# Seven-product scheme extended to part of the FFN down projection, with smaller trims in the delta-rule solve, query norms, first loads and last stores

A Trainium2 kernel in Tile, reviewed for correctness before it was run.

## The reference

~~~python
import jax, jax.numpy as jnp
from jax import lax
import numpy as np
D_MODEL = 1024
BATCH = 1
SEQ = 1024
DEPTH = 1
PLE_DIM = 256
BRANCH_WIDTH = D_MODEL // 2
N_BRANCH = 3
FOX_HEAD_DIM = 64
FOX_HEADS = BRANCH_WIDTH // FOX_HEAD_DIM
FOX_WIDTH = FOX_HEADS * FOX_HEAD_DIM
FOX_BLOCK = 128
SC_WIDTH = BRANCH_WIDTH
SC_KERNEL = 3
DN_HEAD_DIM = 128
DN_HEADS = BRANCH_WIDTH // DN_HEAD_DIM
DN_WIDTH = DN_HEADS * DN_HEAD_DIM
DN_CONV = 4
DN_CHUNK = 64
D_FF = 128 * ((8 * D_MODEL // 3 + 127) // 128)
FFN_CONV = 3
EPS = 1e-6
IN_SIZES = (3 * FOX_WIDTH, FOX_HEADS, 3 * SC_WIDTH, 3 * DN_WIDTH, DN_HEADS, DN_HEADS, DN_WIDTH, N_BRANCH * D_MODEL)
IN_WIDTH = sum(IN_SIZES)
kernel_name = 'hybrid_fox_shortconv_gdn_parallel_block'
def split_cols(t, sizes):
    offs = []
    acc = 0
    for s in sizes[:-1]:
        acc += s
        offs.append(acc)
    return jnp.split(t, offs, axis=-1)
def rmsnorm(x, gain):
    xf = x.astype(jnp.float32)
    y = xf * lax.rsqrt(jnp.mean(xf * xf, axis=-1, keepdims=True) + EPS)
    return (y * gain.astype(jnp.float32)).astype(x.dtype)
def l2norm(x):
    xf = x.astype(jnp.float32)
    return xf * lax.rsqrt(jnp.sum(xf * xf, axis=-1, keepdims=True) + EPS)
def causal_dwconv(x, w):
    k_width, chans = w.shape
    return lax.conv_general_dilated(x, w[:, None, :].astype(x.dtype), window_strides=(1,),
                                    padding=[(k_width - 1, 0)],
                                    dimension_numbers=('NWC', 'WIO', 'NWC'),
                                    feature_group_count=chans)
def forgetting_attention(q, k, v, f_logit, b_f, q_gain, k_gain):
    seq = q.shape[1]
    dh = q.shape[-1]
    q = rmsnorm(q, q_gain).transpose(0, 2, 1, 3)
    k = rmsnorm(k, k_gain).transpose(0, 2, 1, 3)
    v = v.transpose(0, 2, 1, 3)
    log_f = jax.nn.log_sigmoid(f_logit.astype(jnp.float32) + b_f.astype(jnp.float32))
    cum_f = jnp.cumsum(log_f, axis=1).transpose(0, 2, 1)
    scale = dh ** -0.5
    outs = []
    for start in range(0, seq, FOX_BLOCK):
        end = start + FOX_BLOCK
        s = jnp.einsum('bhqd,bhkd->bhqk', q[:, :, start:end], k[:, :, :end],
                       preferred_element_type=jnp.float32) * scale
        s = s + cum_f[:, :, start:end, None] - cum_f[:, :, None, :end]
        causal = jnp.arange(start, end)[:, None] >= jnp.arange(end)[None, :]
        s = jnp.where(causal, s, -jnp.inf)
        pr = jax.nn.softmax(s, axis=-1).astype(v.dtype)
        outs.append(jnp.einsum('bhqk,bhkd->bqhd', pr, v[:, :, :end]))
    return jnp.concatenate(outs, axis=1)
def gated_delta_rule(q, k, v, g, beta):
    bsz, seq, heads, dk = q.shape
    dv = v.shape[-1]
    c = DN_CHUNK
    n_chunks = seq // c
    def to_chunks(t):
        return t.astype(jnp.float32).reshape(bsz, n_chunks, c, heads, -1).transpose(1, 0, 3, 2, 4)
    qc = to_chunks(q) * dk ** -0.5
    kc = to_chunks(k)
    vc = to_chunks(v)
    gc = to_chunks(g[..., None])[..., 0]
    bc = to_chunks(beta[..., None])[..., 0]
    gcum = jnp.cumsum(gc, axis=-1)
    incl = jnp.tril(jnp.ones((c, c), dtype=bool))
    strict = jnp.tril(jnp.ones((c, c), dtype=bool), k=-1)
    decay = jnp.exp(jnp.where(incl, gcum[..., :, None] - gcum[..., None, :], -jnp.inf))
    kb = kc * bc[..., None]
    a_mat = jnp.where(strict, jnp.einsum('nbhid,nbhjd->nbhij', kb, kc) * decay, 0.0) \
        + jnp.eye(c, dtype=jnp.float32)
    rhs = jnp.concatenate([vc * bc[..., None], kb * jnp.exp(gcum)[..., None]], axis=-1)
    sol = lax.linalg.triangular_solve(a_mat, rhs, left_side=True, lower=True, unit_diagonal=True)
    u_val, k_cum = sol[..., :dv], sol[..., dv:]
    qk = jnp.where(incl, jnp.einsum('nbhid,nbhjd->nbhij', qc, kc) * decay, 0.0)
    q_dec = qc * jnp.exp(gcum)[..., None]
    k_dec = kc * jnp.exp(gcum[..., -1:] - gcum)[..., None]
    g_tot = jnp.exp(gcum[..., -1])
    def step(state, xs):
        u_i, kcum_i, qk_i, qdec_i, kdec_i, gtot_i = xs
        v_new = u_i - jnp.einsum('bhck,bhkv->bhcv', kcum_i, state)
        out = jnp.einsum('bhck,bhkv->bhcv', qdec_i, state) + jnp.einsum('bhij,bhjv->bhiv', qk_i, v_new)
        state = state * gtot_i[..., None, None] + jnp.einsum('bhck,bhcv->bhkv', kdec_i, v_new)
        return state, out
    state0 = jnp.zeros((bsz, heads, dk, dv), jnp.float32)
    _, out = lax.scan(step, state0, (u_val, k_cum, qk, q_dec, k_dec, g_tot))
    return out.transpose(1, 0, 3, 2, 4).reshape(bsz, seq, heads, dv)
def hybrid_layer(x, p_i, g_mix, w_in, b_fox_f, fox_q_gain, fox_k_gain, sc_conv_w, dn_conv_w,
                 dn_a_log, dn_dt_bias, dn_norm_gain, w_branch, w_o, g_ffn, w_up, ffn_conv_w,
                 w_down, g_ple, w_ple_gate, w_ple):
    bsz, seq, _ = x.shape
    h = rmsnorm(x, g_mix)
    proj = h @ w_in
    fox_qkv, fox_f, sc_bcv, dn_qkv, dn_b, dn_a, dn_z, br_gate = split_cols(proj, IN_SIZES)
    fq, fk, fv = [t.reshape(bsz, seq, FOX_HEADS, FOX_HEAD_DIM) for t in jnp.split(fox_qkv, 3, axis=-1)]
    y_fox = forgetting_attention(fq, fk, fv, fox_f, b_fox_f, fox_q_gain, fox_k_gain)
    y_fox = y_fox.reshape(bsz, seq, FOX_WIDTH)
    sb, sc, sv = jnp.split(sc_bcv, 3, axis=-1)
    y_sc = sb * causal_dwconv(sc * sv, sc_conv_w)
    dn_qkv = jax.nn.silu(causal_dwconv(dn_qkv, dn_conv_w))
    dq, dk_, dv_ = [t.reshape(bsz, seq, DN_HEADS, DN_HEAD_DIM) for t in jnp.split(dn_qkv, 3, axis=-1)]
    beta = jax.nn.sigmoid(dn_b.astype(jnp.float32))
    g = -jnp.exp(dn_a_log.astype(jnp.float32)) * jax.nn.softplus(dn_a.astype(jnp.float32) + dn_dt_bias.astype(jnp.float32))
    o_dn = gated_delta_rule(l2norm(dq), l2norm(dk_), dv_, g, beta).astype(x.dtype)
    z = dn_z.reshape(bsz, seq, DN_HEADS, DN_HEAD_DIM)
    y_dn = (rmsnorm(o_dn, dn_norm_gain) * jax.nn.silu(z)).reshape(bsz, seq, DN_WIDTH)
    ys = jnp.stack([y_fox, y_sc, y_dn], axis=2)
    gates = jax.nn.sigmoid(br_gate).reshape(bsz, seq, N_BRANCH, D_MODEL)
    merged = jnp.sum(jnp.einsum('bsnc,ncd->bsnd', ys, w_branch) * gates, axis=2)
    x = x + merged @ w_o
    u = causal_dwconv(rmsnorm(x, g_ffn) @ w_up, ffn_conv_w)
    u_gate, u_val = jnp.split(u, 2, axis=-1)
    x = x + (jax.nn.silu(u_gate) * u_val) @ w_down
    x = x + jax.nn.sigmoid(rmsnorm(x, g_ple) @ w_ple_gate) * (p_i.astype(x.dtype) @ w_ple)
    return x
def setup_inputs(seed: int = 0) -> dict:
    key = jax.random.key(seed)
    ks = jax.random.split(key, 24)
    f32 = jnp.float32
    def nrm(k, shape, scale):
        return jax.random.normal(k, shape, f32) * scale
    def gain(k, shape):
        return 1.0 + 0.02 * jax.random.normal(k, shape, f32)
    x = nrm(ks[0], (BATCH, SEQ, D_MODEL), 1.0)
    p = nrm(ks[1], (DEPTH, BATCH, SEQ, PLE_DIM), 1.0)
    g_mix = gain(ks[2], (DEPTH, D_MODEL))
    w_in = nrm(ks[3], (DEPTH, D_MODEL, IN_WIDTH), D_MODEL ** -0.5)
    b_fox_f = jnp.linspace(1.0, 5.0, FOX_HEADS, dtype=f32)[None, :] + nrm(ks[4], (DEPTH, FOX_HEADS), 0.1)
    fox_q_gain = gain(ks[5], (DEPTH, FOX_HEAD_DIM))
    fox_k_gain = gain(ks[6], (DEPTH, FOX_HEAD_DIM))
    sc_conv_w = nrm(ks[7], (DEPTH, SC_KERNEL, SC_WIDTH), SC_KERNEL ** -0.5)
    dn_conv_w = nrm(ks[8], (DEPTH, DN_CONV, 3 * DN_WIDTH), DN_CONV ** -0.5)
    dn_a_log = jnp.log(jax.random.uniform(ks[9], (DEPTH, DN_HEADS), f32, 1.0, 16.0))
    dt = jnp.exp(jax.random.uniform(ks[10], (DEPTH, DN_HEADS), f32, float(np.log(1e-3)), float(np.log(1e-1))))
    dn_dt_bias = dt + jnp.log(-jnp.expm1(-dt))
    dn_norm_gain = gain(ks[11], (DEPTH, DN_HEAD_DIM))
    w_branch = nrm(ks[12], (DEPTH, N_BRANCH, BRANCH_WIDTH, D_MODEL), BRANCH_WIDTH ** -0.5)
    w_o = nrm(ks[13], (DEPTH, D_MODEL, D_MODEL), D_MODEL ** -0.5)
    g_ffn = gain(ks[14], (DEPTH, D_MODEL))
    w_up = nrm(ks[15], (DEPTH, D_MODEL, 2 * D_FF), D_MODEL ** -0.5)
    ffn_conv_w = nrm(ks[16], (DEPTH, FFN_CONV, 2 * D_FF), FFN_CONV ** -0.5)
    w_down = nrm(ks[17], (DEPTH, D_FF, D_MODEL), D_FF ** -0.5)
    g_ple = gain(ks[18], (DEPTH, D_MODEL))
    w_ple_gate = nrm(ks[19], (DEPTH, D_MODEL, D_MODEL), D_MODEL ** -0.5)
    w_ple = nrm(ks[20], (DEPTH, PLE_DIM, D_MODEL), PLE_DIM ** -0.5)
    return {'x': x, 'p': p, 'g_mix': g_mix, 'w_in': w_in, 'b_fox_f': b_fox_f,
            'fox_q_gain': fox_q_gain, 'fox_k_gain': fox_k_gain, 'sc_conv_w': sc_conv_w,
            'dn_conv_w': dn_conv_w, 'dn_a_log': dn_a_log, 'dn_dt_bias': dn_dt_bias,
            'dn_norm_gain': dn_norm_gain, 'w_branch': w_branch, 'w_o': w_o, 'g_ffn': g_ffn,
            'w_up': w_up, 'ffn_conv_w': ffn_conv_w, 'w_down': w_down, 'g_ple': g_ple,
            'w_ple_gate': w_ple_gate, 'w_ple': w_ple}
def reference(x, p, g_mix, w_in, b_fox_f, fox_q_gain, fox_k_gain, sc_conv_w, dn_conv_w,
              dn_a_log, dn_dt_bias, dn_norm_gain, w_branch, w_o, g_ffn, w_up, ffn_conv_w,
              w_down, g_ple, w_ple_gate, w_ple):
    for i in range(DEPTH):
        x = hybrid_layer(x, p[i], g_mix[i], w_in[i], b_fox_f[i], fox_q_gain[i], fox_k_gain[i],
                         sc_conv_w[i], dn_conv_w[i], dn_a_log[i], dn_dt_bias[i], dn_norm_gain[i],
                         w_branch[i], w_o[i], g_ffn[i], w_up[i], ffn_conv_w[i], w_down[i],
                         g_ple[i], w_ple_gate[i], w_ple[i])
    return x
_drawn_inputs = setup_inputs
def setup_inputs(seed=0):
    import zlib
    import numpy as np
    out = dict(_drawn_inputs(seed))
    spreads = {}
    factors = {'g_mix': 2.813,
     'fox_q_gain': 101.24,
     'fox_k_gain': 108.907,
     'dn_norm_gain': 30.253,
     'g_ffn': 13.897,
     'g_ple': 200.0,
     'w_ple_gate': 22.896,
     'p': 8.0,
     'w_ple': 8.0}
    for name, (base, spread) in spreads.items():
        noise = np.random.default_rng([zlib.crc32(name.encode()), seed]).standard_normal(out[name].shape)
        drawn = base * np.exp(spread * noise) if base else spread * noise
        out[name] = __import__('jax').numpy.asarray(drawn.astype(out[name].dtype))
    for name, factor in factors.items():
        out[name] = (out[name] * factor).astype(out[name].dtype)
    return out
~~~

## The kernel before

This version passed the check below.

Parts that the change does not touch are left out, as marked.

~~~python
from contextlib import ExitStack, contextmanager, nullcontext
import concourse.bass as bass
import concourse.tile as tile
from concourse import mybir
from concourse._compat import with_exitstack
F32 = mybir.dt.float32
F32R = mybir.dt.float32r
AF = mybir.ActivationFunctionType
ALU = mybir.AluOpType
AX = mybir.AxisListType
P = 128
T = 1024
D = 1024
KT = D // P
NF = 22
EPS = 1e-6
BIG = 1e30
LOG2E = 1.4426950408889634
LN2_HI, LN2_LO = 0.693145751953125, 1.4286068203094172e-6
ROUND = 1.5 * 2**23
KEPT = (2, 3)
GROUPS = [KEPT, (0, 1, 4, 5), (6, 7, 8, 9), (10, 11, 12, 13), (14, 15, 16, 17), (18, 19, 20, 21)]
TC_ARGS = dict(schedule_with_timeline_sim=True)
LAG, NDVE, WPOOL = 5, 1, 1
WR, WO, SUMS, SUBS = 2, 5, "gvgv", "vvvvvvg"
PLAIN = 2
MM, PQ, SM1, SM2 = 2, 2, 2, 4
PLAN = {"start": "krr", "tail": "rr", "ahead": "r", "recursion": "rrrrrrrr", "solve": "rrrr",
        "steps": ["rr", "r", "r", "r", "r", "r", "r", ""],
        "fox": [["", "", "", "v"],
                ["k", "v", "", ""],
                ["", "", "", "r"],
                ["", "v", "", ""],
                ["kr", "", "q", "v"],
                ["", "", "q", "r"],
                ["", "", "", "q"],
                ["k", "q", "r", ""]]}
NB = (slice(0, 512), slice(512, 1024))
C_G1, C_G2, C_G3, C_QG, C_KG, C_SC, C_DN, C_NG, C_FF = 0, 8, 16, 24, 25, 26, 38, 86, 87
NCOL = C_FF + 132
U_FQ, U_FK, U_FV, U_SB, U_SC, U_SV, U_DN, U_Z, U_GT = 0, 4, 8, 12, 16, 20, 24, 36, 40
@with_exitstack
def hybrid_block(ctx: ExitStack, tc: tile.TileContext, I, out, dbg=None):
    nc = tc.nc
    dbg = dbg or {}
    V, S, G, Q = nc.vector, nc.scalar, nc.gpsimd, nc.sync
# ... lines 47 to 50 left out
    cp = ctx.enter_context(tc.tile_pool(name="cp", bufs=1))
    wp = ctx.enter_context(tc.tile_pool(name="wp", bufs=2))
    xp = ctx.enter_context(tc.tile_pool(name="xp", bufs=16))
    dr = ctx.enter_context(tc.tile_pool(name="dr", bufs=1, space=bass.MemoryType.DRAM))
    scopes, homes = [], {}
    @contextmanager
    def phase(name, psum=None, **roles):
        with ExitStack() as es:
            def pool(n, **k):
                return es.enter_context(tc.tile_pool(name=n, bufs=1, reuse_waits="tile", **k))
            sb = pool(name)
            ps = pool(name + "p", space=bass.MemoryType.PSUM) if psum else None
            old = dict(homes)
            homes.update({r: (sb, n) for r, n in roles.items()})
            homes.update({r: (ps, n) for r, n in (psum or {}).items()})
            scopes.append(sb)
            yield
            scopes.pop()
            homes.clear()
            homes.update(old)
    def pt(tag, bufs, w=512, dt=F32):
        pool, n = homes.setdefault(tag, (scopes[-1], bufs))
        return pool.tile([P, w], dt, tag=tag, name=nm(tag), bufs=n)
    def bank(role):
        pool, n = homes[role]
        return pool.tile([P, 512], F32, tag=role, name=nm(role), bufs=n)
    def mmb():
        return bank("mm")
    def smb():
        return bank("sm")
    def evb():
        return bank("ev")
    def tmp(role="tmp", dt=F32, w=512):
        return pt(role if role in homes else "tmp", 0, 516, dt)[:, 0:w]
    def small(n):
        return cp.tile([P, 8], F32, tag="small", name=nm("small"), bufs=24)[:, 0:n]
    def const(shape, dt, name):
        return cp.tile(shape, dt, tag=name, name=name)
    S.preload_act_table_set("natural_log_exp_and_others")
    cst = const([P, 7, P], F32, "cst")
    cols = const([P, NCOL], F32, "cols")
    rows = const([P, 16], F32, "rows")
    Q.dma_start(cols, I["cols"])
    ident, Uf, maskI, maskS, caus, bdf, off32 = (cst[:, i, :] for i in range(7))
    ones_r = const([P, P], F32R, "ones_r")
    def col(i):
        return cols[:, i : i + 1]
    pe = [None]
    def mm(o, l, r, start, stop, more=False):
        pe[0] = nc.tensor.matmul(o, lhsT=l, rhs=r, start=start, stop=stop, skip_group_check=more)
    def split(h, l, x, eng=None):
        S.activation(h, x, AF.Copy)
        (eng or V).tensor_tensor(out=l, in0=x, in1=h.bitcast(F32), op=ALU.subtract)
    weng = [G if WPOOL else V]
    def wraw(src, n=1024):
        wr = wp.tile([P, 1024], F32, tag="wr", name=nm("wr"), bufs=WR)
        Q.dma_start(wr[:, :n], src)
        return wr
    def wsplit(x, eng):
        m = x.shape[-1]
        w = wp.tile([P, 1024], F32R, tag="wo", name=nm("wo"), bufs=WO)
        h, l = w[:, 0:m], w[:, 512 : 512 + m]
        split(h, l, x, eng)
        return h, l
    def wload(src, n=1024, eng=None):
        wr = wraw(src, n)
        return [wsplit(wr[:, c : min(c + 512, n)], eng or weng[0]) for c in range(0, n, 512)]
    def step(ps, w, j, x, nb, first, last):
        h, l = x
        wh, wl = w[j // 4]
        sl = slice(j % 4 * P, j % 4 * P + P)
        mm(ps, wh[:, sl], h[:, NB[nb]], first, False)
        mm(ps, wh[:, sl], l[:, NB[nb]], False, False)
        mm(ps, wl[:, sl], h[:, NB[nb]], False, last)
    def dense(w, kts, mov, evac, koff=0):
        for nb in range(2):
# ... lines 127 to 129 left out
            evac(nb, ps)
    def product(ps, w, xs, more=False):
        wh, wl = w
        for j, x in enumerate(xs):
            sl = slice(j * P, j * P + P)
            h, l = x[:, 0:512], x[:, 512:1024]
            mm(ps, wh[:, sl], h, j == 0 and not more, False, more)
            mm(ps, wh[:, sl], l, False, False, more)
            mm(ps, wl[:, sl], h, False, j == len(xs) - 1, more)
    def operand(x, new):
        o = new()
        split(o[:, 0:512], o[:, 512:1024], x)
        return o
    def moving_sums(b1, b2, new, eng):
        x11, x12, x21, x22 = b1[:, NB[0]], b1[:, NB[1]], b2[:, NB[0]], b2[:, NB[1]]
        t3, t2, t4 = (pt("u", 4) for _ in range(3))
        for e, o, x, y in zip(eng, (t3, x12, t2, t4), (x22, x12, x22, x21), (x12, x11, x12, t2)):
            (G if e == "g" else V).tensor_tensor(out=o, in0=x, in1=y, op=ALU.subtract)
        return {6: operand(t2, new), 5: operand(x12, new), 7: operand(t3, new), 4: operand(t4, new)}
    def wpair(src):
        w = pt("wq", 3, 1024)
        return w, Q.dma_start(w, src).ins
    def stationary(a, b, m):
        a11, a12, a21, a22 = a[:, 0:m], a[:, m : 2 * m], b[:, 0:m], b[:, m : 2 * m]
        s1, s2, s3, s4 = (pt("ws", 3)[:, 0:m] for _ in range(4))
        for e, o, x, y, op in zip(SUMS, (s1, s2, s3, s4), (a21, s1, a11, a12), (a22, a11, a21, s2), (ALU.add,) + (ALU.subtract,) * 3):
            (G if e == "g" else V).tensor_tensor(out=o, in0=x, in1=y, op=op)
        return {k: lambda x=x, e=e: wsplit(x, G if e == "g" else V)
                for k, x, e in zip((1, 4, 2, 6, 3, 7, 5), (a11, a22, a12, s2, s4, s3, s1), SUBS)}
    def seven(pairs, xs):
        old = None
        for new in [*pairs, None]:
            if new:
                w, (c11, c12, c21, c22), done = new()
                a, b, c = mmb(), mmb(), mmb()
                s1, u2, v = pt("u", 4), pt("u", 4), pt("u", 4)
                product(a, w[1](), xs[1])
                S.activation(s1, a, AF.Copy)
            if old:
                oa, ob, ou2, ow, o12, o21, odone = old
                product(oa, ow[3](), xs[3], True)
                S.activation(o12, oa, AF.Copy)
            if new:
                product(c, w[2](), xs[2])
                V.tensor_tensor(out=c11, in0=c, in1=s1, op=ALU.add)
            if old:
                product(ob, ow[4](), xs[4], True)
                V.tensor_tensor(out=o21, in0=ob, in1=ou2, op=ALU.add)
                odone()
            if new:
                product(a, w[6](), xs[6], True)
                S.activation(u2, a, AF.Copy)
                product(b, w[7](), xs[7])
                product(a, w[5](), xs[5], True)
                S.activation(v, a, AF.Copy)
                V.tensor_tensor(out=c22, in0=b, in1=v, op=ALU.add)
                old = a, b, u2, w, c12, c21, done
    def plain(ws, xs, outs):
        ps = [mmb() for _ in range(4)]
        for k in range(8):
            kt, half = k // 2, k % 2
            for m in range(2):
                wh, wl = ws[2 * m + half]
                sl = slice(kt * P, kt * P + P)
                for nb in range(2):
                    x = xs[half, nb][kt]
                    h, l, o = x[:, 0:512], x[:, 512:1024], ps[2 * m + nb]
                    mm(o, wh[:, sl], h, k == 0, False)
                    mm(o, wh[:, sl], l, False, False)
                    mm(o, wl[:, sl], h, False, k == 7)
        for o, p in zip(outs, ps):
            S.activation(o, p, AF.Copy)
    def rsqrt(ps, scale, neg=False, t=None):
        w = ps.shape[-1]
        y = tmp("y") if w == 512 else small(w)
        if t is None:
            t = tmp("t") if w == 512 else small(w)
        S.activation(t, ps, AF.Ln, scale=scale)
        S.activation(y, t, AF.Exp, scale=-0.5)
        S.activation(t, y, AF.Square)
        V.scalar_tensor_tensor(out=t, in0=t, scalar=(0.5 if neg else -0.5) * scale, in1=ps, op0=ALU.mult, op1=ALU.mult)
        return t, y
    def newton(o, t, y, neg=False):
        V.scalar_tensor_tensor(out=o, in0=t, scalar=-1.5 if neg else 1.5, in1=y, op0=ALU.add, op1=ALU.mult)
    def norm_operand(kt, x, c):
        h, l = (xp.tile([P, T], F32R, tag="xg", name=nm("xg")) for _ in range(2))
        for nb in range(2):
            S.activation(h[:, NB[nb]], x[:, NB[nb]], AF.Copy, scale=col(c + kt))
            V.scalar_tensor_tensor(out=l[:, NB[nb]], in0=x[:, NB[nb]], scalar=col(c + kt),
                                   in1=h.bitcast(F32)[:, NB[nb]], op0=ALU.mult, op1=ALU.subtract)
        return h, l
    def sumsq(acc, x, first, eng=(G, G)):
        for nb in range(2):
            sq = acc[nb] if first else tmp("sq")
            last = S.activation(sq, x[:, NB[nb]], AF.Square).ins
            if not first:
                eng[nb].tensor_tensor(out=acc[nb], in0=acc[nb], in1=sq, op=ALU.add)
        return last
    def make_rstd(acc, between=None):
        r = cp.tile([P, T], F32, tag="rs", name=nm("rs"))
        parts = []
        for nb in range(2):
            h, l = tmp("h", F32R), tmp("l", F32R)
            S.activation(h, acc[nb], AF.Copy)
            V.scalar_tensor_tensor(out=l, in0=acc[nb], scalar=D * EPS / P, in1=h.bitcast(F32),
                                   op0=ALU.add, op1=ALU.subtract)
            parts.append((h, l))
        after = between() if between else None
        for nb in range(2):
            h, l = parts[nb]
            ps = smb()
            with tc.issue_after(after) if after else nullcontext():
                mm(ps, ones_r, h, True, False)
                mm(ps, ones_r, l, False, True)
            newton(r[:, NB[nb]], *rsqrt(ps, 1.0 / D))
        return r
    ydr = [[dr.tile([P, T], F32, tag=f"y{b}{j}", name=f"y{b}{j}") for j in range(4)] for b in range(3)]
    ydn = dr.tile([P, 4, T], F32, tag="ydn", name="ydn")
    qdr = dr.tile([P, 4, T], F32, tag="qdr", name="qdr")
    kdr = dr.tile([P, 4, T], F32, tag="kdr", name="kdr")
    cdr = dr.tile([12, T], F32, tag="cdr", name="cdr")
    vdr = dr.tile([P, 4, T], F32, tag="vdr", name="vdr")
    x2dr, pdr = ([dr.tile([P, T], F32, tag=f"{n}{k}", name=f"{n}{k}") for k in range(8)] for n in ("x2d", "pd"))
    adr = [dr.tile([P, T], F32, tag=f"ad{f}", name=f"ad{f}") for f in range(NF)]
    gall = const([P, 12, 8], F32, "gall")
    Gc = gall[:, 8:12, :]
    beta, eG, eGt, kdx, nbe, ssq_q = (const([P, 4, 8], F32, n) for n in
                                          ("beta", "eG", "eGt", "kdx", "nbe", "ssqq"))
    bd_r = const([P, P], F32R, "bd_r")
    U_r = const([P, P], F32R, "U_r")
    early, xg = {}, []
    spare = {"r": [*range(U_SB, U_DN), *range(U_Z, U_GT)] + [U_GT + 8 * b + dt for b in (0, 2) for dt in range(8)]}
    def first_norm():
        ones_f = pt("ones_f", 1, P)
        V.memset(ones_f, 1.0)
        V.tensor_copy(ones_r, ones_f)
        wsr, wsp = pt("wsr", 1, P), pt("wsp", 1, 256, F32R)
        pair = wsp.rearrange("p (k t c) -> p k t c", t=2, c=16)
        Q.dma_start(wsr, I["wsm"])
        S.activation(pair[:, :, 0], wsr.rearrange("p (k c) -> p k c", c=16), AF.Copy)
        V.tensor_tensor(out=pair[:, :, 1], in0=wsr.rearrange("p (k c) -> p k c", c=16),
                        in1=pair[:, :, 0].bitcast(F32), op=ALU.subtract)
        acc = [pt("acc", 2) for _ in range(2)]
        xr = [pt("xr", 8, T) for _ in range(KT)]
        few, pq, pr_ = ([bank(r) for _ in range(2)] for r in ("sm", "mm", "sm"))
        for kt in range(KT):
            Q.dma_start(xr[kt], I["xT"][kt])
            xg.append(norm_operand(kt, xr[kt], C_G1))
            if kt == 0:
                wq = wload(I["win"][U_FQ], eng=V)
            if kt == 2:
                wr, _, _, evac = raw_tile(spare["r"].pop(0), V)
            if kt:
                sumsq(acc, xr[kt - 1], kt == 1, (V, V))
        sumsq(acc, xr[KT - 1], False, (V, V))
        for kt in range(KT):
            for nb in range(2):
                h, l = xg[kt]
                for n, x in ((32, h), (16, l)) if kt == 0 else ((16, l), (32, h)):
                    mm(few[nb][:n], wsp[:, kt * 32 : kt * 32 + n], x[:, NB[nb]], kt == 0 and n == 32,
                       kt == KT - 1 and n == 32)
            for w, ps in ((wq, pq), (wr, pr_)):
                for nb in range(2):
                    step(ps[nb], w, kt, xg[kt], nb, kt == 0, kt == KT - 1)
        for nb in range(2):
            evac(nb, pr_[nb])
        Q.dma_start(cst, I["cst"])
        Q.dma_start(rows, I["rows"])
        V.tensor_copy(bd_r, bdf)
        V.tensor_copy(U_r, Uf)
        early[U_FQ] = pq
        rs = make_rstd(acc)
        w, _, _, evac = raw_tile(spare["r"].pop(0))
        for nb in range(2):
            ps = bank("sm")
            for kt in range(KT):
                step(ps, w, kt, xg[kt], nb, kt == 0, kt == KT - 1)
            evac(nb, ps)
        return rs, few
    def exp32(x):
# ... lines 310 to 312 left out
        V.tensor_scalar(out=n, in0=x, scalar1=LOG2E, scalar2=ROUND, op0=ALU.mult, op1=ALU.add)
        V.tensor_scalar(out=n, in0=n, scalar1=-ROUND, scalar2=None, op0=ALU.add)
        V.tensor_scalar(out=k, in0=n, scalar1=127.0, scalar2=None, op0=ALU.add)
        V.tensor_scalar(out=k, in0=k, scalar1=23, scalar2=None, op0=ALU.logical_shift_left)
        V.scalar_tensor_tensor(out=r, in0=n, scalar=-LN2_HI, in1=x, op0=ALU.mult, op1=ALU.add)
        V.scalar_tensor_tensor(out=r, in0=n, scalar=-LN2_LO, in1=r, op0=ALU.mult, op1=ALU.add)
        V.tensor_scalar(out=x, in0=r, scalar1=1.0 / 5040, scalar2=None, op0=ALU.mult)
        for c in (720, 120, 24, 6, 2, 1):
            V.scalar_tensor_tensor(out=x, in0=x, scalar=1.0 / c, in1=r, op0=ALU.add, op1=ALU.mult)
# ... lines 322 to 403 left out
    def conv_in(nb, prev, k):
# ... lines 405 to 409 left out
        return cv
    def conv_out(cv, c0, k):
        o = tmp("o")
        S.activation(o, cv[:, 0:512], AF.Copy, scale=col(c0))
# ... lines 414 to 418 left out
    def raw_tile(u, eng=None):
        raw[u] = dr.tile([P, T], F32, tag=f"r{u}", name=f"r{u}")
# ... lines 421 to 552 left out
    eb = [P, 4, P]
    def chunk(t):
        return t.rearrange("p (h i) -> p h i", i=P)
    def hs(h):
        return slice(h * P, h * P + P)
    def dump():
# ... lines 559 to 598 left out
    def dn_solve():
        A, TT = (pt(n, 1, 4096).rearrange("p (x j) -> p x j", j=P) for n in ("A", "TT"))
        for c in range(8):
            G.memset(TT[:, 4 * c : 4 * c + 4, :], 0.0)
        for c in range(8):
            _, ee = decay(c, maskS, ALU.max, -1.0)
            kc = pt("kc", 4)
            Q.dma_start(chunk(kc), kdr[:, :, hs(c)])
            ps = smb()
            for h in range(4):
                mm(ps[:, hs(h)], kc[:, hs(h)], kc[:, hs(h)], True, True)
            for h in range(4):
                V.scalar_tensor_tensor(out=A[:, 4 * c + h, :], in0=ps[:, hs(h)], scalar=beta[:, h, c : c + 1],
                                       in1=ee[:, hs(h)], op0=ALU.mult, op1=ALU.mult)
        LA, TL = pt("LA", 1, 1024), pt("TL", 1, 1024)
        L3 = LA.rearrange("p (j r) -> p j r", r=32)
        for b in range(4):
            p = slice(32 * b, 32 * b + 32)
            V.transpose(out=L3[p], in_=A[p, :, p].rearrange("p x j -> p j x"))
        V.memset(TL, 0.0)
        V.memset(TL[:, 0:1024:33], 1.0)
        TL = TL.rearrange("p (r c) -> p r c", c=32)
        for r in range(1, 32):
            pv = pt("pr", 1, 1024)[:, 0 : r * r].rearrange("p (c j) -> p c j", j=r)
            V.tensor_tensor(out=pv, in0=TL[:, 0:r, 0:r].rearrange("p j c -> p c j"),
                            in1=L3[:, 0:r, r].unsqueeze(1).to_broadcast([P, r, r]), op=ALU.mult)
            V.tensor_reduce(out=TL[:, r, 0:r], in_=pv, axis=AX.X, op=ALU.add, negate=True)
        for b in range(4):
            p = slice(32 * b, 32 * b + 32)
            V.transpose(out=TT[p, :, p].rearrange("p x c -> p c x"), in_=TL[p].rearrange("p r c -> p c r"))
        filler(PLAN["recursion"], 0)
        Ac, Tc = ([x[:, 4 * c : 4 * c + 4, :] for c in range(8)] for x in (A, TT))
        Xs, ws, w2s = [], {}, {}
        def to64(c):
            Xt = pt("X", 8)
            G.memset(Xt, 0.0)
            for b in range(4):
                p = slice(32 * b, 32 * b + 32)
                V.transpose(out=chunk(Xt)[p, :, p], in_=Tc[c][p, :, p])
            Xs.append(Xt)
            A1 = pt("A1", 1)
            G.tensor_tensor(out=chunk(A1), in0=Ac[c], in1=cbc(off32), op=ALU.mult)
            pw = smb()
            for h in range(4):
                mm(pw[:, hs(h)], A1[:, hs(h)], Xt[:, hs(h)], True, True)
            ws[c] = pt("sw", 2)
            S.activation(ws[c], pw, AF.Copy)
        def add64(c):
            px, pt_ = smb(), smb()
            for h in range(4):
                mm(px[:, hs(h)], Tc[c][:, h, :], ws[c][:, hs(h)], True, True)
            for h in range(4):
                mm(pt_[:, hs(h)], ws[c][:, hs(h)], Tc[c][:, h, :], True, True)
            V.tensor_tensor(out=Xs[c], in0=Xs[c], in1=px, op=ALU.subtract)
            V.tensor_tensor(out=Tc[c], in0=Tc[c], in1=chunk(pt_), op=ALU.subtract)
        def to128(c):
            p2 = smb()
            for h in range(4):
                mm(p2[0:64, h * 64 : h * 64 + 64], Ac[c][64:128, h, 0:64], chunk(Xs[c])[64:128, h, 64:128], True, True)
            w2s[c] = pt("w2", 2, 256)
            S.activation(w2s[c][0:64], p2[0:64, 0:256], AF.Copy)
        def add128(c):
            p3 = smb()
            for h in range(4):
                f = slice(h * 64, h * 64 + 64)
                mm(p3[0:64, f], Tc[c][0:64, h, 0:64], w2s[c][0:64, f], True, True)
            S.activation(chunk(Xs[c])[0:64, :, 64:128], p3[0:64, 0:256].rearrange("p (h c) -> p h c", c=64),
                         AF.Copy, scale=-1.0)
        for k in range(11):
            for i, f in enumerate((to64, add64, to128, add128)):
                if 0 <= k - i < 8:
                    f(k - i)
        return Xs
    def dn_prep(c):
        kc, qc, vc = pt("ks", 2), pt("qc", 2), pt("vc", 2)
        for t, d in ((kc, kdr), (qc, qdr), (vc, vdr)):
            Q.dma_start(chunk(t), d[:, :, hs(c)])
        kdt, bv, pd, qe = (pt(t, 2) for t in ("kdt", "bv", "pd", "qe"))
        pk_ = evb()
        for h in range(4):
            nc.tensor.transpose(pk_[:, hs(h)], kc[:, hs(h)], ident)
        V.tensor_tensor(out=chunk(kdt), in0=chunk(pk_), in1=bc(kdx, c), op=ALU.mult)
        pv_ = evb()
        for h in range(4):
            nc.tensor.transpose(pv_[:, hs(h)], vc[:, hs(h)], ident)
        V.tensor_tensor(out=chunk(bv), in0=chunk(pv_), in1=bc(beta, c), op=ALU.mult)
        S.activation(qe, qc, AF.Square)
        pq_ = evb()
        for h in range(4):
            mm(pq_[:, h : h + 1], qe[:, hs(h)], Uf[:, 127:128], True, True)
        V.tensor_copy(ssq_q[:, :, c], pq_[:, 0:4])
        gb, et = decay(c, maskI, ALU.min, 1.0)
        S.activation(qe, gb, AF.Exp)
        G.tensor_tensor(out=qe, in0=qe, in1=qc, op=ALU.mult)
        ps = evb()
        for h in range(4):
            mm(ps[:, hs(h)], kc[:, hs(h)], qc[:, hs(h)], True, True)
        V.tensor_tensor(out=pd, in0=ps, in1=et, op=ALU.mult)
        return kc, kdt, bv, pd, qe
    def dn_state(c, Sst, X, kc, kdt, bv, pd, qe):
        w = bv
        if c:
            w = pt("w", 1)
            pa = smb()
            for h in range(4):
                mm(pa[:, hs(h)], kc[:, hs(h)], Sst[:, hs(h)], True, True)
            for h in range(4):
                V.scalar_tensor_tensor(out=w[:, hs(h)], in0=pa[:, hs(h)], scalar=nbe[:, h, c : c + 1],
                                       in1=bv[:, hs(h)], op0=ALU.mult, op1=ALU.add)
        pvn = smb()
        for h in range(4):
            mm(pvn[:, hs(h)], X[:, hs(h)], w[:, hs(h)], True, True)
        vn = pt("vn", 2)
        S.activation(vn, pvn, AF.Copy)
        if c == 7:
            return vn, None
        pst_ = smb()
        for h in range(4):
            mm(pst_[:, hs(h)], kdt[:, hs(h)], vn[:, hs(h)], True, True)
        Sn = pt("S", 3)
        if c == 0:
            V.tensor_copy(Sn, pst_)
        else:
            for h in range(4):
                V.scalar_tensor_tensor(out=Sn[:, hs(h)], in0=Sst[:, hs(h)], scalar=eGt[:, h, c : c + 1],
                                       in1=pst_[:, hs(h)], op0=ALU.mult, op1=ALU.add)
        return vn, Sn
    def dn_out(c, Sst, vn, pd, qe):
        po = bank("po")
        for h in range(4):
            if c:
                mm(po[:, hs(h)], qe[:, hs(h)], Sst[:, hs(h)], True, False)
            mm(po[:, hs(h)], pd[:, hs(h)], vn[:, hs(h)], c == 0, True)
        so, s2, ro = small(4), small(4), small(4)
        for h in range(4):
            S.activation(dump(), po[:, hs(h)], AF.Square, accum_out=so[:, h : h + 1])
        V.tensor_scalar(out=s2, in0=ssq_q[:, :, c], scalar1=EPS, scalar2=P * EPS, op0=ALU.add, op1=ALU.mult)
        V.scalar_tensor_tensor(out=so, in0=so, scalar=1.0 / P, in1=s2, op0=ALU.mult, op1=ALU.add)
        newton(ro, *rsqrt(so, 1.0))
        o = pt("on", 1)
        V.tensor_tensor(out=chunk(o), in0=chunk(po), in1=ro.unsqueeze(2).to_broadcast(eb), op=ALU.mult)
        def turn():
            pot = bank("po")
# ... lines 742 to 816 left out
    def xgt():
        return xp.tile([P, T], F32R, tag="xg", name=nm("xg"))
    def big(dt=F32):
        return pt("a", 16, T, dt)
    with phase("la", psum=dict(mm=6, sm=2), a=16, wq=3):
        with phase("me", tmp=9, sg=4, yr=4):
# ... lines 823 to 855 left out
            for dt in range(8):
                gdr[dt] = dr.tile([P, T], F32, tag=f"g{dt}", name=f"g{dt}")
# ... lines 858 to 899 left out
            x2s = []
            def ev_o(nb, ps, x2):
                V.tensor_tensor(out=x2[:, NB[nb]], in0=ps, in1=x2[:, NB[nb]], op=ALU.add)
            for dt in range(8):
# ... lines 904 to 926 left out
            wple = {}
            def ple(dts):
                for dt in dts:
                    if dt % 4 == 0:
                        wple[dt // 4] = wload(I["wple"][dt // 4])
                    def ev_p(nb, ps, dt=dt):
                        t = pt("sg", 4)
                        S.activation(t, ps, AF.Copy)
                        Q.dma_start(pdr[dt][:, NB[nb]], t)
                    dense(wple[dt // 4], 2, ph, ev_p, koff=2 * (dt % 4))
                return pe[0].ins
            rs2 = make_rstd(acc, lambda: ple(range(3)))
            ple(range(3, 8))
            first = [wpair(I["wup"][0])[0], wpair(I["wup"][NF])[0]]
            with tc.issue_after(summed):
                first = [wsplit(x, V) for w in first for x in (w[:, 0:512], w[:, 512:1024])]
        with phase("up"):
            def taps(cv, c0):
                o = pt("o", 3, T)
                S.activation(o, cv[:, 0:T], AF.Copy, scale=col(c0))
                for i in (1, 2):
                    V.scalar_tensor_tensor(out=o, in0=cv[:, i : i + T], scalar=col(c0 + i), in1=o,
                                           op0=ALU.mult, op1=ALU.add)
                return o
            stored = []
            def padded():
                cs = pt("cg", 2, T + 4), pt("cw", 2, T + 4)
                for c in cs:
                    G.memset(c[:, 0:2], 0.0)
                return cs
            def spans(*cs):
                return [c[:, 2 + 512 * nb : 514 + 512 * nb] for c in cs for nb in range(2)]
            acts, ahead = {}, {}
            def fetch(f):
                acts[f], ins = wpair(adr[f])
                return ins
            def gated(f, cg, cv):
                if f == NF - 1:
                    with tc.issue_after(stored[-1]):
                        for g in GROUPS[1][:3]:
                            fetch(g)
                        for dt in range(8):
                            ahead[dt] = big()
                            Q.dma_start(ahead[dt], x2dr[dt])
                o = taps(cg, C_FF + 3 * f)
                sg = cg[:, 2 : T + 2]
                S.activation(sg, o, AF.Sigmoid)
                G.tensor_tensor(out=sg, in0=o, in1=sg, op=ALU.mult)
                o = taps(cv, C_FF + 3 * (NF + f))
                V.tensor_tensor(out=o, in0=o, in1=sg, op=ALU.mult)
                if f in KEPT:
                    acts[f] = xgt(), xgt()
                    split(*acts[f], o)
                else:
                    stored.append(Q.dma_start(adr[f], o).ins)
            def up(f):
                w = stationary(wpair(I["wup"][f])[0], wraw(I["wup"][NF + f]), 512)
                cg, cv = padded()
                return w, spans(cg, cv), lambda: gated(f, cg, cv)
            halves = {(h, nb): [] for h in range(2) for nb in range(2)}
            for k in range(4):
                for h in range(2):
                    x = x2s[k + 4 * h]
                    V.scalar_tensor_tensor(out=x, in0=x, scalar=col(C_G2 + k + 4 * h), in1=rs2, op0=ALU.mult, op1=ALU.mult)
                    for nb in range(2):
                        halves[h, nb].append(operand(x[:, NB[nb]], xgt))
            xs = {1: halves[0, 0], 2: halves[1, 0], 3: halves[1, 1], 4: [], 5: [], 6: [], 7: []}
            for f in range(PLAIN):
                cg, cv = padded()
                if f:
                    wa, wb = wpair(I["wup"][f])[0], wpair(I["wup"][NF + f])[0]
                    first = [wsplit(x, V) for x in (wa[:, 0:512], wa[:, 512:1024], wb[:, 0:512], wb[:, 512:1024])]
                plain(first, halves, spans(cg, cv))
                gated(f, cg, cv)
                for k in (2 * f, 2 * f + 1):
                    for i, t in moving_sums(x2s[k], x2s[k + 4], lambda: big(F32R), "vvvv").items():
                        xs[i].append(t)
            seven([lambda f=f: up(f) for f in range(PLAIN, NF)], xs)
        with phase("do", tmp=8, sg=4):
            def act(f):
                if f in KEPT:
                    return
                if f not in acts:
                    ahead["ins"] = fetch(f)
                h, l = xgt(), xgt()
                split(h, l, acts[f])
                acts[f] = h, l
            x2 = [ahead[dt] for dt in range(8)]
            c0 = 0
            for g in GROUPS:
                for f in g:
                    act(f)
                n = len(g)
                for d2 in range(4):
                    w = wload(I["wdn"][:, c0 : c0 + 256 * n], 256 * n)
                    c0 += 256 * n
                    for dt in (2 * d2, 2 * d2 + 1):
                        def ev(nb, ps, dt=dt):
                            V.tensor_tensor(out=x2[dt][:, NB[nb]], in0=ps, in1=x2[dt][:, NB[nb]], op=ALU.add)
                        dense(w, n, [acts[f] for f in g], ev, koff=n * (dt % 2))
            acc = [tmp() for _ in range(2)]
            xg3 = []
            for dt in range(8):
                sumsq(acc, x2[dt], dt == 0)
                xg3.append(norm_operand(dt, x2[dt], C_G3))
            rs3 = make_rstd(acc)
            for dt in range(8):
                def ev_f(nb, ps, dt=dt):
                    part = pt("sg", 4)
                    with tc.issue_after(ahead["ins"]):
                        Q.dma_start(part, pdr[dt][:, NB[nb]])
                    g = tmp()
                    V.tensor_tensor(out=g, in0=ps, in1=rs3[:, NB[nb]], op=ALU.mult)
                    S.activation(g, g, AF.Sigmoid)
                    V.tensor_tensor(out=g, in0=part, in1=g, op=ALU.mult)
                    V.tensor_tensor(out=g, in0=g, in1=x2[dt][:, NB[nb]], op=ALU.add)
                    Q.dma_start(out[dt][:, NB[nb]], g)
                dense(wload(I["wpg"][dt]), KT, xg3, ev_f)
    for n, o in dbg.items():
        if n.startswith("y"):
            for j in range(4):
                Q.dma_start(o[j], ydr[int(n[1])][j])
def layout(inputs):
    import numpy as np
    a = {k: np.asarray(v) for k, v in inputs.items()}
    f32 = np.float32
    def units(w, kt):
        m = w.shape[1] // P
        return np.ascontiguousarray(w.reshape(kt, P, m, P).transpose(2, 1, 0, 3).reshape(m, P, kt * P))
    w_in = a["w_in"][0]
    big = [w_in[:, 0:1536], w_in[:, 1544:3080], w_in[:, 3080:4616], w_in[:, 4624:8208]]
    small = np.concatenate([w_in[:, 1536:1544], w_in[:, 4616:4624]], axis=1)
    o = {}
    o["xT"] = np.ascontiguousarray(a["x"][0].T.reshape(KT, P, T))
    o["pT"] = np.ascontiguousarray(a["p"][0, 0].T.reshape(2, P, T))
    o["win"] = np.concatenate([units(w, KT) for w in big], axis=0)
    o["wsm"] = np.ascontiguousarray(small.reshape(KT, P, 16).transpose(1, 0, 2).reshape(P, KT * 16))
    wb = a["w_branch"][0].reshape(3, 4, P, 4, 2, P)
    o["wbr"] = np.ascontiguousarray(wb.transpose(0, 3, 2, 4, 1, 5).reshape(12, P, 1024))
    o["wo"] = units(a["w_o"][0], KT)
    o["wup"] = units(a["w_up"][0], KT)
    wd = a["w_down"][0].reshape(NF, P, 4, 2, P)
    o["wdn"] = np.ascontiguousarray(np.concatenate(
        [wd[list(g)].transpose(1, 2, 3, 0, 4).reshape(P, -1) for g in GROUPS], axis=1))
    o["wpg"] = units(a["w_ple_gate"][0], KT)
    wp = a["w_ple"][0].reshape(2, P, 2, 4, P)
    o["wple"] = np.ascontiguousarray(wp.transpose(2, 1, 3, 0, 4).reshape(2, P, 1024))
    def cols(v):
        return v.reshape(-1, P).T
    def taps(w):
        k, c = w.shape
        return w.reshape(k, c // P, P).transpose(2, 1, 0).reshape(P, -1)
    o["cols"] = np.ascontiguousarray(np.concatenate([
        cols(a["g_mix"][0]), cols(a["g_ffn"][0]), cols(a["g_ple"][0]),
        cols(np.concatenate([a["fox_q_gain"][0]] * 2)), cols(np.concatenate([a["fox_k_gain"][0]] * 2)),
        taps(a["sc_conv_w"][0]), taps(a["dn_conv_w"][0]), cols(a["dn_norm_gain"][0]), taps(a["ffn_conv_w"][0]),
    ], axis=1))
    row = np.concatenate([a["b_fox_f"][0], a["dn_dt_bias"][0], a["dn_a_log"][0]])
    o["rows"] = np.ascontiguousarray(np.broadcast_to(row, (P, 16)))
    i, j = np.arange(P)[:, None], np.arange(P)[None, :]
    z = f32(0)
    o["cst"] = np.stack([
# ... lines 1089 to 1094 left out
def kernel(**inputs):
# ... lines 1096 to 1100 left out
    I = {n: nc.dram_tensor(n, a.shape, F32, kind="ExternalInput").ap() for n, a in arrays.items()}
    out = nc.dram_tensor("outT", (KT, P, T), F32, kind="ExternalOutput").ap()
# ... lines 1103 to 1108 left out
~~~

## The change

The change cuts TensorE work in the down projection by running twelve of the 22 activation tiles through the same seven-product block multiplication that the up projection uses, adding each result block straight into the residual tiles. `seven` now takes an evacuation callback so that both projections can share it. The delta-rule solve updates only the 64x64 corner that a later step reads, and the query sums of squares move from fp32 matmuls to split F32R ones. The first loads are spread over two queues and the last output tile is processed in halves, to shorten the start and the end.

~~~diff
--- before.py
+++ after.py
@@ -18,9 +18,9 @@
 LOG2E = 1.4426950408889634
 LN2_HI, LN2_LO = 0.693145751953125, 1.4286068203094172e-6
 ROUND = 1.5 * 2**23
 KEPT = (2, 3)
-GROUPS = [KEPT, (0, 1, 4, 5), (6, 7, 8, 9), (10, 11, 12, 13), (14, 15, 16, 17), (18, 19, 20, 21)]
+GROUPS = [KEPT, (0, 1, 4, 5), (6, 8, 10, 7, 9, 11), (12, 13, 14, 15), (16, 18, 20, 17, 19, 21)]
 TC_ARGS = dict(schedule_with_timeline_sim=True)
 LAG, NDVE, WPOOL = 5, 1, 1
 WR, WO, SUMS, SUBS = 2, 5, "gvgv", "vvvvvvg"
 PLAIN = 2
@@ -89,9 +89,9 @@
     S.preload_act_table_set("natural_log_exp_and_others")
     cst = const([P, 7, P], F32, "cst")
     cols = const([P, NCOL], F32, "cols")
     rows = const([P, 16], F32, "rows")
-    Q.dma_start(cols, I["cols"])
+    S.dma_start(cols, I["cols"])
     ident, Uf, maskI, maskS, caus, bdf, off32 = (cst[:, i, :] for i in range(7))
     ones_r = const([P, P], F32R, "ones_r")
     def col(i):
         return cols[:, i : i + 1]
@@ -159,32 +159,32 @@
     def seven(pairs, xs):
         old = None
         for new in [*pairs, None]:
             if new:
-                w, (c11, c12, c21, c22), done = new()
+                w, ev, done = new()
                 a, b, c = mmb(), mmb(), mmb()
                 s1, u2, v = pt("u", 4), pt("u", 4), pt("u", 4)
                 product(a, w[1](), xs[1])
                 S.activation(s1, a, AF.Copy)
             if old:
-                oa, ob, ou2, ow, o12, o21, odone = old
+                oa, ob, ou2, ow, oev, odone = old
                 product(oa, ow[3](), xs[3], True)
-                S.activation(o12, oa, AF.Copy)
+                oev(0, 1, oa)
             if new:
                 product(c, w[2](), xs[2])
-                V.tensor_tensor(out=c11, in0=c, in1=s1, op=ALU.add)
+                ev(0, 0, c, s1)
             if old:
                 product(ob, ow[4](), xs[4], True)
-                V.tensor_tensor(out=o21, in0=ob, in1=ou2, op=ALU.add)
+                oev(1, 0, ob, ou2)
                 odone()
             if new:
                 product(a, w[6](), xs[6], True)
                 S.activation(u2, a, AF.Copy)
                 product(b, w[7](), xs[7])
                 product(a, w[5](), xs[5], True)
                 S.activation(v, a, AF.Copy)
-                V.tensor_tensor(out=c22, in0=b, in1=v, op=ALU.add)
-                old = a, b, u2, w, c12, c21, done
+                ev(1, 1, b, v)
+                old = a, b, u2, w, ev, done
     def plain(ws, xs, outs):
         ps = [mmb() for _ in range(4)]
         for k in range(8):
             kt, half = k // 2, k % 2
@@ -264,17 +264,18 @@
         V.memset(ones_f, 1.0)
         V.tensor_copy(ones_r, ones_f)
         wsr, wsp = pt("wsr", 1, P), pt("wsp", 1, 256, F32R)
         pair = wsp.rearrange("p (k t c) -> p k t c", t=2, c=16)
-        Q.dma_start(wsr, I["wsm"])
+        S.dma_start(wsr, I["wsm"])
         S.activation(pair[:, :, 0], wsr.rearrange("p (k c) -> p k c", c=16), AF.Copy)
         V.tensor_tensor(out=pair[:, :, 1], in0=wsr.rearrange("p (k c) -> p k c", c=16),
                         in1=pair[:, :, 0].bitcast(F32), op=ALU.subtract)
         acc = [pt("acc", 2) for _ in range(2)]
         xr = [pt("xr", 8, T) for _ in range(KT)]
         few, pq, pr_ = ([bank(r) for _ in range(2)] for r in ("sm", "mm", "sm"))
         for kt in range(KT):
-            Q.dma_start(xr[kt], I["xT"][kt])
+            for nb in NB if kt == 0 else (slice(0, T),):
+                Q.dma_start(xr[kt][:, nb], I["xT"][kt][:, nb])
             xg.append(norm_operand(kt, xr[kt], C_G1))
             if kt == 0:
                 wq = wload(I["win"][U_FQ], eng=V)
             if kt == 2:
@@ -647,11 +648,12 @@
             px, pt_ = smb(), smb()
             for h in range(4):
                 mm(px[:, hs(h)], Tc[c][:, h, :], ws[c][:, hs(h)], True, True)
             for h in range(4):
-                mm(pt_[:, hs(h)], ws[c][:, hs(h)], Tc[c][:, h, :], True, True)
+                mm(pt_[0:64, h * 64 : h * 64 + 64], ws[c][0:64, h * P : h * P + 64], Tc[c][0:64, h, 0:64], True, True)
             V.tensor_tensor(out=Xs[c], in0=Xs[c], in1=px, op=ALU.subtract)
-            V.tensor_tensor(out=Tc[c], in0=Tc[c], in1=chunk(pt_), op=ALU.subtract)
+            t = Tc[c][0:64, :, 0:64]
+            V.tensor_tensor(out=t, in0=t, in1=pt_[0:64, 0:256].rearrange("p (h i) -> p h i", i=64), op=ALU.subtract)
         def to128(c):
             p2 = smb()
             for h in range(4):
                 mm(p2[0:64, h * 64 : h * 64 + 64], Ac[c][64:128, h, 0:64], chunk(Xs[c])[64:128, h, 64:128], True, True)
@@ -681,13 +683,16 @@
         pv_ = evb()
         for h in range(4):
             nc.tensor.transpose(pv_[:, hs(h)], vc[:, hs(h)], ident)
         V.tensor_tensor(out=chunk(bv), in0=chunk(pv_), in1=bc(beta, c), op=ALU.mult)
+        qh, ql = pt("qh", 2, 512, F32R), pt("ql", 2, 512, F32R)
         S.activation(qe, qc, AF.Square)
+        split(qh, ql, qe)
         pq_ = evb()
         for h in range(4):
-            mm(pq_[:, h : h + 1], qe[:, hs(h)], Uf[:, 127:128], True, True)
-        V.tensor_copy(ssq_q[:, :, c], pq_[:, 0:4])
+            mm(pq_[:, 2 * h : 2 * h + 2], qh[:, hs(h)], ones_r[:, 0:2], True, False)
+            mm(pq_[:, 2 * h : 2 * h + 2], ql[:, hs(h)], ones_r[:, 0:2], False, True)
+        V.tensor_copy(ssq_q[:, :, c], pq_[:, 0:8:2])
         gb, et = decay(c, maskI, ALU.min, 1.0)
         S.activation(qe, gb, AF.Exp)
         G.tensor_tensor(out=qe, in0=qe, in1=qc, op=ALU.mult)
         ps = evb()
@@ -980,10 +985,16 @@
                 else:
                     stored.append(Q.dma_start(adr[f], o).ins)
             def up(f):
                 w = stationary(wpair(I["wup"][f])[0], wraw(I["wup"][NF + f]), 512)
-                cg, cv = padded()
-                return w, spans(cg, cv), lambda: gated(f, cg, cv)
+                cs = padded()
+                def ev(m, nb, ps, more=None):
+                    o = cs[m][:, 2 + 512 * nb : 514 + 512 * nb]
+                    if more is None:
+                        S.activation(o, ps, AF.Copy)
+                    else:
+                        V.tensor_tensor(out=o, in0=ps, in1=more, op=ALU.add)
+                return w, ev, lambda: gated(f, *cs)
             halves = {(h, nb): [] for h in range(2) for nb in range(2)}
             for k in range(4):
                 for h in range(2):
                     x = x2s[k + 4 * h]
@@ -1001,30 +1012,55 @@
                 for k in (2 * f, 2 * f + 1):
                     for i, t in moving_sums(x2s[k], x2s[k + 4], lambda: big(F32R), "vvvv").items():
                         xs[i].append(t)
             seven([lambda f=f: up(f) for f in range(PLAIN, NF)], xs)
-        with phase("do", tmp=8, sg=4):
+        x2 = [ahead[dt] for dt in range(8)]
+        with phase("do", u=4, ws=3):
             def act(f):
                 if f in KEPT:
                     return
                 if f not in acts:
                     ahead["ins"] = fetch(f)
                 h, l = xgt(), xgt()
                 split(h, l, acts[f])
                 acts[f] = h, l
-            x2 = [ahead[dt] for dt in range(8)]
+            def down(f, c0):
+                xs = {k: [] for k in range(1, 8)}
+                room = [xgt] * 6 + [lambda: big(F32R)] * 8 + [lambda: pt("bx", 7, T, F32R)] * 7
+                def new():
+                    return room.pop()()
+                for i in range(3):
+                    b1, b2 = (fetch(k) and acts[k] for k in (f[i], f[i + 3]))
+                    for k, x in ((1, b1[:, NB[0]]), (2, b2[:, NB[0]]), (3, b2[:, NB[1]])):
+                        xs[k].append(operand(x, new))
+                    for k, t in moving_sums(b1, b2, new, "vvvv").items():
+                        xs[k].append(t)
+                def pair(d2):
+                    w = [wraw(I["wdn"][:, c : c + 768], 768) for c in range(c0 + 1536 * d2, c0 + 1536 * d2 + 1536, 768)]
+                    def ev(m, nb, ps, more=None):
+                        o = x2[2 * d2 + m][:, NB[nb]]
+                        V.tensor_tensor(out=o if more is None else more, in0=ps, in1=o if more is None else more, op=ALU.add)
+                        if more is not None:
+                            (G if m == nb else V).tensor_tensor(out=o, in0=o, in1=more, op=ALU.add)
+                    return stationary(*w, 384), ev, lambda: None
+                seven([lambda d2=d2: pair(d2) for d2 in range(4)], xs)
             c0 = 0
             for g in GROUPS:
+                n = len(g)
+                if n == 6:
+                    down(g, c0)
+                    c0 += 6144
+                    continue
                 for f in g:
                     act(f)
-                n = len(g)
                 for d2 in range(4):
                     w = wload(I["wdn"][:, c0 : c0 + 256 * n], 256 * n)
                     c0 += 256 * n
                     for dt in (2 * d2, 2 * d2 + 1):
                         def ev(nb, ps, dt=dt):
                             V.tensor_tensor(out=x2[dt][:, NB[nb]], in0=ps, in1=x2[dt][:, NB[nb]], op=ALU.add)
                         dense(w, n, [acts[f] for f in g], ev, koff=n * (dt % 2))
+        with phase("ple", tmp=8, sg=4):
             acc = [tmp() for _ in range(2)]
             xg3 = []
             for dt in range(8):
                 sumsq(acc, x2[dt], dt == 0)
@@ -1034,14 +1070,16 @@
                 def ev_f(nb, ps, dt=dt):
                     part = pt("sg", 4)
                     with tc.issue_after(ahead["ins"]):
                         Q.dma_start(part, pdr[dt][:, NB[nb]])
-                    g = tmp()
-                    V.tensor_tensor(out=g, in0=ps, in1=rs3[:, NB[nb]], op=ALU.mult)
-                    S.activation(g, g, AF.Sigmoid)
-                    V.tensor_tensor(out=g, in0=part, in1=g, op=ALU.mult)
-                    V.tensor_tensor(out=g, in0=g, in1=x2[dt][:, NB[nb]], op=ALU.add)
-                    Q.dma_start(out[dt][:, NB[nb]], g)
+                    gs, n = tmp(), 256 if (dt, nb) == (7, 1) else 512
+                    for c in range(0, 512, n):
+                        g, s = gs[:, c : c + n], slice(512 * nb + c, 512 * nb + c + n)
+                        V.tensor_tensor(out=g, in0=ps[:, c : c + n], in1=rs3[:, s], op=ALU.mult)
+                        S.activation(g, g, AF.Sigmoid)
+                        V.tensor_tensor(out=g, in0=part[:, c : c + n], in1=g, op=ALU.mult)
+                        V.tensor_tensor(out=g, in0=g, in1=x2[dt][:, s], op=ALU.add)
+                        Q.dma_start(out[dt][:, s], g)
                 dense(wload(I["wpg"][dt]), KT, xg3, ev_f)
     for n, o in dbg.items():
         if n.startswith("y"):
             for j in range(4):
~~~

## The check

The check is the build for the chip, then a run in the instruction-level simulator with its race detector on. The run must end, and the outputs must be finite and agree with the reference within bounds. The ways it can end:

A. it passes
B. a data race: two accesses to the same memory (SBUF, PSUM or DRAM) that nothing orders, a PSUM bank conflict among them
C. a semaphore race: a wait that different increments can meet, or an increment or clear that is not ordered with a wait and can change what the wait sees
D. deadlock or hang: instructions wait on each other for ever, whether the build finds the cycle, the simulator stops, or the run times out
E. NaN or inf turns up in an output or on the way
F. wrong values: finite, but they differ from the reference by more than the check allows
G. a read of memory that was never written or still holds another tile's data, or an access out of bounds
H. the build refuses the kernel: no space, an operand or instruction that the hardware rules do not allow, or a check of the builder such as low-precision accumulation
I. the chip stops the program with an error

## The review, before the run

**Indices of the down projection.** `layout` stores each group as [P, 4, 2, n, P]. For n = 6, one `d2` is 1536 columns and each output half is 768, which matches `range(c0 + 1536 * d2, ..., 768)` and `c0 += 6144`. `stationary(*w, 384)` cuts each half into the first three and last three tiles. `down` pairs `f[i]` with `f[i + 3]`, so the contraction halves agree. The groups cover 2+4+6+4+6 = 22 tiles.

**Algebra.** Operands 1, 2, 3 are x11, x21, x22, as in the up projection. They are split before `moving_sums` overwrites x12. The new `ev` overwrites `s1`, `u2` or `v` with `ps + more`, and none is read again. C12 comes from bank `a` alone, so `more is None` is right. `ev` in `up` addresses the same spans as before. GpSimd gets only SBUF operands (`o` and `more`).

**Slots in "do".**
- `room` holds 6 + 8 + 7 = 21 entries for 3 x 7 operands.
- Tag `a` has 16 slots. `x2` holds 8, leaving 8 for `big(F32R)`.
- Tag `xg` has 16: kept 4, group one 8, the first `down` 6. The last two wait for the first dense group, which needs nothing later.
- `wq` has 3 slots and each pair needs two.
- `u` has four slots. `moving_sums` needs three, and `seven` carries only `u2` across iterations.

**`wr`, two slots now serving both a and b.** b(d+1) waits for the split `w[4]` of d, which is traced after `w[2]` of d+1. That needs a(d+1), hence release of a(d), hence s4(d). s4(d) needs a `ws` slot, freed by `w[7]` or `w[5]` of d. None of these needs b(d+1), so the chain stalls but has no cycle. `wo` (5) takes the splits in product order.

**PSUM.** `seven` needs three new banks plus two old, against six. The changed evacuations read the banks at the same points as before.

**Space.** "do" is 8 + 6 + 28 KiB = 43008 bytes; "up" is about 43072 (`cg`, `cw`, `o`, `u`, `ws`). It fits where "up" fitted. "ple" is smaller.

**`ahead["ins"]`** is still set: `act(5)` and then 12 to 15 set it. It now names an earlier fetch, which only loosens an order-only edge. `fetch(k) and acts[k]` relies on an instruction object being truthy.

**`add64`.** `TT` is zeroed and only its 32x32 diagonal blocks are written, so rows 64 to 127 of columns 0 to 63 are zero and K = 64 suffices. Only `Tc[c][0:64, h, 0:64]` is read afterwards, by `add128`. All of `pt_[0:64, 0:256]` is written before it is read. The `px` matmuls read the old `Tc`; the write after them is a tracked dependency.

**`ssq_q`.** `ones_r` replaces the all-ones column of `Uf`. Each head opens and closes its group before the next start. The Trainium skill's PSUM page says a start clears bits and not data, so earlier heads survive. `0:8:2` picks one of two equal columns. `qe` is split before `Exp` overwrites it.

**Start and end.** The `for nb in NB if ...` expression loads both halves of the first tile. DMA from the scalar queue is an ordinary hardware-generated one. The last tile's halves are disjoint in `gs`, `ps` and `out`.

**Numerics.** The gate argument is scaled heavily (200 x 22.9), so errors in `x2` are amplified. The splits carry high and low parts with three products, and the up projection already passes with this scheme. Twelve tiles of it in the down projection should add a comparable error.

**Least trust:** `qh` and `ql` add 8 KiB in the delta-rule phase, whose budget and other tags are not shown. After that come the `wr` chain and the amplified rounding.

A 0.81, B 0.02, C 0.01, D 0.04, E 0.01, F 0.04, G 0.01, H 0.05, I 0.01

Forecast: A

## The result

The version passed the check. It also gave the right result on a Trainium2 chip.

## Which parts matter

Each of these was run through the same check:

- the change without its part at lines 22 to 93 (from `GROUPS = [KEPT, (0, 1, 4, 5), (6, 7, 8, 9), (10, 11, 12, 13), (14, 15,`) of the kernel before: passed the check
- the change without its part at lines 1014 to 1043 (from `x2 = [ahead[dt] for dt in range(8)]`) of the kernel before: was refused by the build ("IndexError: slice (None, Some(1536), None) for dimension 1 is out of range [0, 1024] for [128, 1024] /   line 1116, in kernel: hybrid_block(tc, I, out) /   line 1033, in hybrid_block: w = wload(I["wdn"][:, c0 : c0 + 256 * n], 256 * n)")

## Why

**The weight layout and its reader agree.** `GROUPS` drives both `layout` and the loop. For six tiles one `d2` is 2 x 6 x 128 = 1536 columns, read as two 768-wide halves. `down` pairs `f[i]` with `f[i + 3]`, and `stationary(*w, 384)` cuts after the third tile. A run decides what happens without the branch: the new `GROUPS` with the old loop asks `wload` for 256 x 6 = 1536 columns of a 1024-wide tile, and the build refuses it with the printed IndexError.

**Operands are taken before they are overwritten.** `moving_sums` writes `x12` in place. `operand(x, new)` for products 1, 2 and 3 comes first in the code and reads x11, x21 and x22, none of which it overwrites. Product 5 is meant to use the changed `x12`.

**Operand room is exact.** The list has 6 + 8 + 7 = 21 entries for 3 x 7 calls. `pop()` takes `bx` seven times, then `big` eight times, then `xgt` six times. Tag `a` has 16 slots and the residual tiles in `x2` hold 8. `x2` lives in the outer `a` pool, so it survives from "do" into "ple". One entry fewer would make `room.pop()` fail at build (not run).

**The `wr` ring has two slots and now carries both weight tiles.** In code order, trip d+1 of `seven` first calls `new()`, which writes a(d+1) and b(d+1). Next it splits `w[1]` of d+1, `w[3]` of d, `w[2]` of d+1 and `w[4]` of d. The waiter is the write of b(d+1). The holder is b(d), last read by `w[4]` of d, later in the code.

Of the weight tiles and sums, the three splits of that trip before it need only a(d+1) and s4(d). The sums of d+1 are traced earlier and do need b(d+1), but no split up to `w[4]` of d reads them. Tile a(d+1) needs the release of a(d), whose readers include s4(d). That sum needs a fourth `ws` tile out of three slots, freed by `w[7]` or `w[5]` of d, which need neither a(d+1) nor b(d+1). So there is a stall and no cycle. Moving the split of a sum that needs b(d+1), such as `w[6]` of d+1, ahead of `w[4]` of d in the `wo` order could have closed one (not run).

**Evacuation.** `ev` adds the finished bank into `s1`, `u2` or `v`, whose old value nothing else reads afterwards, then adds that into `x2`. The C12 block has no extra term and goes straight from the bank. GpSimd gets SBUF operands only.

**Delta-rule solve.** `TT` is zeroed and then filled on its 32x32 diagonal, so rows 64 to 127 of columns 0 to 63 are zero and K = 64 loses nothing. `add128` reads only `Tc[c][0:64, h, 0:64]`. `px`, which reads the whole old tile, stands before the update.

**Query sums.** Each head's high and low products form one closed group on two columns, and `0:8:2` picks one of each equal pair. `qe` is split before `Exp` overwrites it.

**What the runs settle.** With old `GROUPS` and the old `cols` load, no group has six tiles, so `down` never runs. That version passes, which clears the solve, the query sums, the callbacks in `up` and the "ple" phase without it. The full version clears `down`. No run isolates the solve or the query sums, no error margin is printed, and the gain in time is not shown.

## On a chip

The version gave the right result on a Trainium2 chip, so for that run the values are settled. The Trainium skill's page "ScalarE: Activation LUTs" gives error budgets for exp and sigmoid, and lists none for ln. Speed on the chip rests on nothing shown.

## The review in hindsight

The forecast was right. The deciding step was the `wr` chain: "None of these needs b(d+1), so the chain stalls but has no cycle." It followed the two slots through `ws` and the split order instead of stopping at the fact that a later instruction frees the slot. The count of 21 operands against `room`, and the zero rows of `TT` behind K = 64, closed the other two likely faults from printed code.

The least trust went to the space for `qh` and `ql`, whose phase budget lies in parts left out. Both the full version and the one with old `GROUPS` built with those tiles, so that doubt is closed by runs and not by the review. No real flaw shows in the reasoning.

## What to carry to other kernels

When a host-side table such as `GROUPS` changes, check each loop that reads the packed array with the new sizes: here the old loop met a 1536-column slice of a 1024-wide tile. When a ring of slots takes on a second tile per trip, write down every reader of each slot in code order and check that nothing any of those readers must wait for, through data or through slot order, needs the tile that waits. When a matmul is cut to a corner, show that the dropped rows are zero and that no later step reads the dropped outputs.
